# A change to a kernel

A Trainium2 kernel in raw Bass. Each change is traced through the code before it is run; then its result is given, and at the end why.

## The inputs

From the reference program:

~~~python
D_MODEL = 1024
BATCH = 1
SEQ = 512
DEPTH = 2
CHUNK = 64
Q_BLOCK = 128
D_RNN = 1024
N_RNN_BLOCKS = 8
RNN_BLOCK = D_RNN // N_RNN_BLOCKS
CONV_WIDTH = 4
LRU_C = 8.0
N_HEADS = 16
HEAD_DIM = 64
D_ATTN = N_HEADS * HEAD_DIM
D_FF = 2816
EPS = 1e-6
N_BRANCH = 2
OFF_LRU_X = 0
OFF_LRU_G = OFF_LRU_X + D_RNN
OFF_Q = OFF_LRU_G + D_RNN
OFF_K = OFF_Q + D_ATTN
OFF_V = OFF_K + D_ATTN
OFF_F = OFF_V + D_ATTN
OFF_GATE = OFF_F + N_HEADS
D_IN = OFF_GATE + N_BRANCH * D_MODEL
DEPTH_2 = 1
MEM_LEN = 256
NEG_INF = -1e30
CONV_WIDTH_2 = 512
CONV_KERNEL = 31
NSA_HEADS = 8
NSA_WIDTH = NSA_HEADS * HEAD_DIM
NSA_KV_GROUPS = 2
HEADS_PER_GROUP = NSA_HEADS // NSA_KV_GROUPS
KV_WIDTH = NSA_KV_GROUPS * HEAD_DIM
MIX_WIDTH = CONV_WIDTH_2 + NSA_WIDTH
ROT_DIM = HEAD_DIM // 4
ROPE_THETA = 500000.0
CMP_BLOCK = 32
CMP_STRIDE = 16
CMP_HIDDEN = 128
SEL_BLOCK = 64
N_SELECT = 16
N_LOCAL_SEL = 2
FORCED_SCORE = 1e9
WINDOW = 512
WIN_Q_BLOCK = 128
SEL_Q_CHUNK = 32
MEM_HEADS = 4
def setup_inputs(seed=0):
    out = dict(first_inputs(seed))
    for name, value in second_inputs(seed + 1).items():
        if name != "x":
            out[name + "_2"] = value
    return out
def setup_inputs(seed=0):
    import zlib
    import numpy as np
    out = dict(_drawn_inputs(seed))
    spreads = {}
    factors = {'g_ffn1': 4.264,
     'g_mix': 4.881,
     'b_gate': 8.0,
     'b_a': 8.0,
     'b_x': 8.0,
     'g_q': 8.0,
     'g_k': 8.0,
     'g_ffn2': 5.128,
     'mix_norm_g_2': 7.314,
     'conv_dw_b_2': 4.234,
     'conv_ln_g_2': 7.425,
     'conv_ln_b_2': 8.0,
     'cmp_pos_2': 8.0,
     'cmp_b1_2': 8.0,
     'cmp_b2_2': 8.0,
     'mem_q_norm_g_2': 8.0,
     'mem_kv_norm_g_2': 8.0,
     'peer_norm_g_2': 8.0,
     'peer_w_q_2': 4.932,
     'peer_sub_keys_2': 4.938,
     'peer_u_2': 5.479,
     'peer_v_2': 4.963,
     'final_norm_g_2': 2.819}
    for name, (base, spread) in spreads.items():
        noise = np.random.default_rng([zlib.crc32(name.encode()), seed]).standard_normal(out[name].shape)
        drawn = base * np.exp(spread * noise) if base else spread * noise
        out[name] = __import__('jax').numpy.asarray(drawn.astype(out[name].dtype))
    for name, factor in factors.items():
        out[name] = (out[name] * factor).astype(out[name].dtype)
    return out
~~~

## The kernel

This version passes the check below. Parts that the changes do not touch are left out, as marked.

~~~python
import numpy as np
import concourse.bass as bass
from concourse import mybir
from contextlib import ExitStack
F32 = mybir.dt.float32
F32R = mybir.dt.float32r
U32 = mybir.dt.uint32
I32 = mybir.dt.int32
ACT = mybir.ActivationFunctionType
ALU = mybir.AluOpType
AX = mybir.AxisListType
P = 128
# ... lines 13 to 24 left out
PRM = {}
# ... lines 26 to 75 left out
    def sem(self, name):
        if name not in self.sems:
            self.sems[name] = self.stack.enter_context(self.nc.semaphore(name))
        return self.sems[name]
# ... lines 80 to 84 left out
def carry_wait(c, eng):
    eng.sem_inc(c.sem("wait_carried"), 1)
# ... lines 87 to 103 left out
def act_split(c, act, t, p, loads):
    act.wait_ge(c.sem(f"w_loaded{p}"), loads * 16 + 16)
    act.wait_ge(c.sem("tile_done"), t + 1)
# ... lines 107 to 119 left out
def pe_pair_tile(c, pe, tile, XH, XL, width=S):
    pe.wait_ge(c.sem("w_split"), tile.t + 1)
    pe.wait_ge(c.sem("ps_done"), tile.n + 1)
# ... lines 123 to 128 left out
    last.then_inc(c.sem("tile_done"), 1)
# ... lines 130 to 162 left out
def pe_ffn(c, pe, cur, v):
# ... lines 164 to 166 left out
    for tile, k0 in down_tiles(pe, cur):
# ... lines 168 to 176 left out
        last.then_inc(c.sem("tile_done"), 1)
# ... lines 178 to 192 left out
def act_ffn(c, act, cur, v):
    for tile in tiles(act, cur, FC):
        act_next(c, act, tile)
        act.wait_ge(c.sem("tile_done"), tile.t + 3)
        s = tile.b // 2
        c.nc.scalar.activation(c.SIL[:, s, :], c.PB[:, tile.b, :], ACT.Silu).then_inc(c.sem("silu"), 1)
        act.wait_ge(c.sem("ps_done"), tile.n + 3)
# ... lines 200 to 204 left out
def dve_ffn(c, dve, cur, v):
    base = v * FC
    for tile in tiles(dve, cur, FC):
# ... lines 208 to 210 left out
        c.nc.vector.tensor_tensor(c.PROD[:, s, :], c.SIL[:, s, :], c.PB[:, tile.b + 1, :], ALU.mult)\
            .then_inc(c.sem("ps_done"), 1)
# ... lines 213 to 218 left out
    dve.wait_ge(c.sem("tile_done"), tile.t + 3)
# ... lines 220 to 226 left out
def pe_lru(c, pe, cur, l):
# ... lines 228 to 231 left out
    for tile in tiles(pe, cur, 1, 0):
# ... lines 233 to 236 left out
        for k, n, b in wax_pairs(cur):
            pe.wait_ge(c.sem("ps_done"), n + 1)
# ... lines 239 to 243 left out
        last.then_inc(c.sem("tile_done"), 1)
    cur.n += DC
    phase_end(c, pe, cur)
def act_lru(c, act, cur, l):
    for tile in tiles(act, cur, 4):
        act_next(c, act, tile)
        act.wait_ge(c.sem("tile_done"), tile.t + 3)
        for m in range(2):
            last = c.nc.scalar.activation(c.ZX[:, tile.k * 2 + m, 3:], c.PB[:, tile.b + m, :], ACT.Copy)
        last.then_inc(c.sem("ps_done"), 1)
    for tile in tiles(act, cur, 4):
        act_next(c, act, tile)
        act.wait_ge(c.sem("tile_done"), tile.t + 3)
        for m in range(2):
            last = c.nc.scalar.activation(c.LG[:, tile.k * 2 + m, :], c.PB[:, tile.b + m, :], ACT.Gelu_apprx_tanh)
        last.then_inc(c.sem("ps_done"), 1)
    act.wait_ge(c.sem("conv_out"), l + 1)
    c.nc.scalar.activation(c.YH[:, :, :], c.XR[:, :, :], ACT.Copy).then_inc(c.sem("conv_hi"), 1)
    for tile in tiles(act, cur, 1, 0):
        act_next(c, act, tile)
        for k, n, b in wax_pairs(cur):
            if k < DC - 1:
                act.wait_ge(c.sem("gates_full"), l * (DC - 1) + k + 1)
            else:
                act.wait_ge(c.sem("tile_done"), tile.t + 3)
            s = k % 2
            c.nc.scalar.activation(c.RG[:, s, 0, :], c.PB[:, b, :], ACT.Exp, bias=c.NBA[:, l, k:k + 1], scale=-1.0)
            c.nc.scalar.activation(c.RG[:, s, 1, :], c.PB[:, b + 1, :], ACT.Exp, bias=c.NBX[:, l, k:k + 1],
                                   scale=-1.0).then_inc(c.sem("ps_done"), 1)
# ... lines 273 to 282 left out
def dve_lru(c, dve, cur, l):
# ... lines 284 to 288 left out
    dve.wait_ge(c.sem("ps_done"), cur.base_n + (cur.n + 2))
# ... lines 290 to 306 left out
    for tile in tiles(dve, cur, 1, 0):
        dve_next(c, dve, tile)
        for k, n, b in wax_pairs(cur):
            s = k % 2
            dve.wait_ge(c.sem("ps_done"), n + 3)
# ... lines 312 to 339 left out
def act_gated(c, act, cur, l, branch):
    for tile in gated_tiles(act, cur):
        act_next(c, act, tile)
        if tile.gate:
            act.wait_ge(c.sem("tile_done"), tile.t + 3)
            act.wait_ge(c.sem("ps_done"), tile.n + 2)
# ... lines 346 to 349 left out
            last.then_inc(c.sem("ps_done"), 1)
# ... lines 351 to 359 left out
def dve_gated(c, dve, cur, l, branch):
    V = c.nc.vector
    for tile in gated_tiles(dve, cur):
        dve_next(c, dve, tile)
        if not tile.gate:
            dve.wait_ge(c.sem("ps_done"), tile.n + 2)
            dve.wait_ge(c.sem("tile_done"), tile.t + 3)
            if branch == 0:
                V.tensor_tensor(c.M[:, bass.ds(tile.pair * 2, 2), :], c.PB[:, tile.b:tile.b + 2, :],
                                c.SG[:, :, :], ALU.mult).then_inc(c.sem("ps_done"), 1)
            else:
                V.tensor_tensor(c.SG2[:, :, :], c.PB[:, tile.b:tile.b + 2, :], c.SG[:, :, :],
                                ALU.mult).then_inc(c.sem("ps_done"), 1)
# ... lines 373 to 388 left out
def dve_residual(c, dve, cur):
    for tile in tiles(dve, cur, 4):
        dve_next(c, dve, tile)
        dve.wait_ge(c.sem("tile_done"), tile.t + 3)
        xs = c.X[:, bass.ds(tile.k * 2, 2), :]
        c.nc.vector.tensor_tensor(xs, xs, c.PB[:, tile.b:tile.b + 2, :], ALU.add).then_inc(c.sem("ps_done"), 1)
# ... lines 395 to 401 left out
def pe_steps(c, pe, st):
    def scores(j):
        if j < len(st.steps):
            pe.wait_ge(c.sem("p_ready"), st.count + (j + 1))
            st.steps[j]["scores"](c.PB[:, 6 + j % 2, :]).then_inc(c.sem("s_ready"), 1)
    def turn(j):
        pe.wait_ge(c.sem("p_ready"), st.count + (j + 3))
        pe.wait_ge(c.sem("pt_copied"), st.count + (j + 1))
# ... lines 410 to 412 left out
        last.then_inc(c.sem("pt_ready"), 1)
    def product(j):
        step = st.steps[j]
        pe.wait_ge(c.sem("pt_copied"), st.count + (j + 3))
# ... lines 417 to 422 left out
        last.then_inc(c.sem("pv_done"), 1)
# ... lines 424 to 431 left out
def dve_steps(c, dve, st):
# ... lines 433 to 438 left out
    def copy(j):
        dve.wait_ge(c.sem("pt_ready"), st.count + (j + 3))
        dve.wait_ge(c.sem("pv_done"), st.count + (j + 1))
        bl = blocks(st.steps[j]["nk"])
        w = bl[0][1]
        c.nc.vector.tensor_copy(st.PT[:w, j % 2, :len(bl) * P], c.PB[:w, 4 + j % 2, :len(bl) * P])\
            .then_inc(c.sem("pt_copied"), 1)
# ... lines 446 to 452 left out
def act_steps(c, act, st):
    for j, step in enumerate(st.steps):
        nk = step["nk"]
        act.wait_ge(c.sem("m_ready"), st.count + (j + 1))
        act.wait_ge(c.sem("pt_ready"), st.count + (j + 1))
        c.nc.scalar.activation(st.PM[:, j % 2, :nk], c.PB[:, 6 + j % 2, :nk], ACT.Exp,
                               bias=c.NM[:, j % 2:j % 2 + 1], scale=1.0, accum_out=st.SUM[:, st.sums[j]:st.sums[j] + 1])\
            .then_inc(c.sem("p_ready"), 1)
# ... lines 461 to 465 left out
def pe_token_tile(c, pe, tile, XH, XL, tokens=S):
    pe.wait_ge(c.sem("w_split"), tile.t + 1)
    pe.wait_ge(c.sem("ps_done"), tile.n + 1)
# ... lines 469 to 475 left out
    last.then_inc(c.sem("tile_done"), 1)
def act_values(c, act, cur, V, width, tokens=S):
    for tile in tiles(act, cur, width // 256):
        act_next(c, act, tile)
        act.wait_ge(c.sem("tile_done"), tile.t + 3)
# ... lines 481 to 483 left out
        last.then_inc(c.sem("ps_done"), 1)
# ... lines 485 to 487 left out
def pe_forget(c, pe, cur):
    for tile in tiles(pe, cur, 1, 2):
        pe.wait_ge(c.sem("w_split"), tile.t + 1)
        pe.wait_ge(c.sem("ps_done"), tile.n + 1)
# ... lines 492 to 496 left out
        last.then_inc(c.sem("tile_done"), 1)
# ... lines 498 to 519 left out
def dve_forget(c, dve, cur, l):
    V = c.nc.vector
    F = c.FW
    for tile in tiles(dve, cur, 1, 2):
        dve_next(c, dve, tile)
        dve.wait_ge(c.sem("tile_done"), tile.t + 3)
        col = PRM["b_f"][0]
        V.tensor_scalar(F[:, 0, :], c.PB[:, tile.b, :], c.PR[:, l, col:col + 1], None, ALU.add)\
            .then_inc(c.sem("ps_done"), 2)
# ... lines 529 to 594 left out
    tile, before = Tile(cur, 0, PAIRS - 1, 1), Tile(cur, 0, PAIRS - 2, 1)
# ... lines 596 to 601 left out
def act_attention(c, act, cur, l):
# ... lines 603 to 605 left out
    def squares(tile):
        act.wait_ge(c.sem("tile_done"), tile.t + 3)
# ... lines 608 to 619 left out
def dve_attention(c, dve, cur, l):
# ... lines 621 to 632 left out
            col = PRM["g_k"][0]
            V.scalar_tensor_tensor(out=c.KZ[hh][own, :], in0=c.PB[own, b + 1, :], scalar=c.PR[own, l, col:col + 1],
                                   in1=c.RS2[own, 1, :], op0=ALU.mult, op1=ALU.mult)
            last = V.tensor_scalar(c.QZ[hh][other, :], c.CQ[other, :], c.HMASK[other, bass.ds(i * 2 + hh, 1)], None,
                                   ALU.mult)
        last.then_inc(c.sem("qk_ready"), 1)
    def attend(i, b, n):
        dve_steps(c, dve, Steps((base + i) * 8, [{"nk": P * qb + P} for hh, qb in JS], (c.PM, c.PT, c.SUM)))
        V.reciprocal(c.SUM[:, 0:8], c.SUM[:, 0:8])
        dve.drain()
        dve.wait_ge(c.sem("pv_done"), (base + i) * 8 + 10)
        V.tensor_tensor(c.OQ[:, :, :].rearrange("p q (h d) -> p (q h) d", h=2),
                        c.PB[:, b, :].rearrange("p (e d) -> p e d", d=HD),
                        c.SUM[:, 0:8].unsqueeze(2).to_broadcast([P, 8, HD]), ALU.mult).then_inc(c.sem("o_ready"), 1)
        dve.wait_ge(c.sem("ot_hi"), base + i + 1)
        V.tensor_tensor(c.YL[:, i, :], c.PB[:, b + 1, :], c.YH[:, i, :].bitcast(F32), ALU.subtract)\
            .then_inc(c.sem("ps_done"), 1)
    pair_schedule(c, dve, cur, "dve", norm, attend)
    phase_end(c, dve, cur)
CONSTS = {}
for _n, _w in (("ident", 128), ("ones", 128), ("ones_head", 128), ("causal", 128), ("head_mask", 16)):
    CONSTS[_n] = (sum(w for _, w in CONSTS.values()), _w)
NCONST = sum(w for _, w in CONSTS.values())
def constants():
    t = np.zeros((P, NCONST), np.float32)
    def put(name, a):
        at, w = CONSTS[name]
        t[:, at:at + w] = a
    i = np.arange(P)
    put("ident", np.eye(P))
    put("ones", 1.0)
    put("ones_head", (i[:, None] // HD == i[None, :] // HD))
    put("causal", np.where(i[None, :] <= i[:, None], 0.0, NEG))
    put("head_mask", (i[:, None] % 32 == np.arange(16)[None, :]))
    return t
def allocate(c):
    c.PB = c.stack.enter_context(c.nc.psum_tensor("PB", [P, 8, S], F32))
    c.X = c.sb("X", [P, DC, S])
    c.XH, c.XL = c.sb("XH", [P, DC, S], F32R), c.sb("XL", [P, DC, S], F32R)
    c.RAW = [c.sb(f"RAW{i}", [P, TILE]) for i in range(2)]
    c.WH = [c.sb(f"WH{i}", [P, TILE], F32R) for i in range(2)]
    c.WL = [c.sb(f"WL{i}", [P, TILE], F32R) for i in range(2)]
    c.PR = c.sb("PR", [P, LAYERS, NPRM])
    c.CT = c.sb("CT", [P, NCONST])
    for attr, name in (("IDENT", "ident"), ("ONES", "ones"), ("ONESB", "ones_head"), ("CAUSAL", "causal"),
                       ("HMASK", "head_mask")):
        at, w = CONSTS[name]
        setattr_free(c, attr, c.CT[:, at:at + w])
    c.EPSC = c.sb("EPSC", [P, 1])
    c.NBA, c.NBX = c.sb("NBA", [P, LAYERS, DC]), c.sb("NBX", [P, LAYERS, DC])
    c.SPP, c.SPN = c.sb("SPP", [P, LAYERS, DC]), c.sb("SPN", [P, LAYERS, DC])
    c.GQ8 = c.sb("GQ8", [P, LAYERS, 1])
    allocate2(c)
    c.NM, c.SUM = c.sb("NM", [P, 2]), c.sb("SUM", [P, 8])
    with ExitStack() as s:
        c.SQ = c.sb("SQ", [P, DC, S], F32, s)
        c.RS = c.sb("RS", [P, S], F32, s)
        c.LW = c.sb("LW", [P, 6, LAYERS, DC], F32, s)
    with ExitStack() as s:
        c.HH, c.HL = c.sb("HH", [P, FC, S], F32R, s), c.sb("HL", [P, FC, S], F32R, s)
        c.SIL, c.PROD = c.sb("SIL", [P, 2, S], F32, s), c.sb("PROD", [P, 2, S], F32, s)
    with ExitStack() as y:
        c.YH, c.YL = c.sb("YH", [P, DC, S], F32R, y), c.sb("YL", [P, DC, S], F32R, y)
        with ExitStack() as s:
            c.ZX = c.sb("ZX", [P, DC, S + 3], F32, s)
            c.XR, c.LG, c.AA = (c.sb(n, [P, DC, S], F32, s) for n in ("XR", "LG", "AA"))
            c.RG = c.sb("RG", [P, 2, 2, S], F32, s)
        c.M = c.sb("M", [P, DC, S], F32, y)
        with ExitStack() as s:
            c.SG, c.SG2 = c.sb("SG", [P, 2, S], F32, s), c.sb("SG2", [P, 2, S], F32, s)
        with ExitStack() as s:
            c.V = c.sb("V", [P, QB, D], F32, s)
            c.FW = c.sb("FW", [P, 5, S], F32, s)
            c.CQ = c.sb("CQ", [P, S], F32, s)
            c.KZ = [c.sb(f"KZ{i}", [P, S], F32, s) for i in range(2)]
            c.QZ = [c.sb(f"QZ{i}", [P, S], F32, s) for i in range(2)]
            c.SQ2, c.RS2 = c.sb("SQ2", [P, 2, S], F32, s), c.sb("RS2", [P, 2, S], F32, s)
            c.PM, c.PT = c.sb("PM", [P, 2, S], F32, s), c.sb("PT", [P, 2, S], F32, s)
            c.OQ = c.sb("OQ", [P, QB, P], F32, s)
    allocate2_arena(c)
def setattr_free(c, name, value):
    c.__dict__[name] = value
def sp_setup(c, sp, d):
    sp.dma_start(c.X[:, :, :], d["x"]).then_inc(c.sem("x_loaded"), 16)
    sp.dma_start(c.CT[:, :], d["consts"]).then_inc(c.sem("tables_loaded"), 16)
    sp.dma_start(c.PR[:, :, :], d["params"]).then_inc(c.sem("params_loaded"), 16)
    sp.dma_start(c.PR2[:, :], d["params2"]).then_inc(c.sem("params2_loaded"), 16)
    sp.dma_start(c.CT2[:, :], d["consts2"]).then_inc(c.sem("tables2_loaded"), 16)
def pe_setup(c, pe):
    for name in ("tile_done", "ps_done", "p_ready", "pt_copied", "pv_done", "pt_ready", "gm_full",
                 "gm_copied", "y_added"):
        pe.sem_inc(c.sem(name), 2)
    pe.wait_ge(c.sem("tables_loaded"), 16)
    pe.wait_ge(c.sem("tables2_loaded"), 16)
    pe.wait_ge(c.sem("params2_loaded"), 16)
def prm(c, name):
    at, w = PRM[name]
    return c.PR[:, :, at:at + w]
def act_setup(c, act):
    act.wait_ge(c.sem("lam_abs"), 1)
    c.nc.scalar.activation(c.LW[:, 1], c.LW[:, 1], ACT.Exp, scale=-1.0).then_inc(c.sem("lam_exp"), 1)
    act.wait_ge(c.sem("setup_done"), 1)
    act.wait_ge(c.sem("x_loaded"), 16)
def dve_setup(c, dve):
    V = c.nc.vector
    V.memset(c.EPSC[:, :], EPS)
    dve.wait_ge(c.sem("params_loaded"), 16)
    dve.wait_ge(c.sem("tables_loaded"), 16)
    dve.wait_ge(c.sem("tables2_loaded"), 16)
    dve.wait_ge(c.sem("params2_loaded"), 16)
    V.tensor_scalar(c.NBA[:, :, :], prm(c, "b_a"), -1.0, None, ALU.mult)
    V.tensor_scalar(c.NBX[:, :, :], prm(c, "b_x"), -1.0, None, ALU.mult)
    V.tensor_scalar(c.GQ8[:, :, :], prm(c, "g_q"), HD ** -0.5, None, ALU.mult)
    L = c.LW
    V.tensor_scalar(L[:, 0], prm(c, "lam"), -1.0, None, ALU.mult)
    dve.drain()
    V.tensor_tensor(L[:, 1], L[:, 0], prm(c, "lam"), ALU.max).then_inc(c.sem("lam_abs"), 1)
    V.tensor_scalar_max(L[:, 0], L[:, 0], 0.0)
    dve.wait_ge(c.sem("lam_exp"), 1)
    dve_log1p(c, dve, L[:, 1], L[:, 2], L[:, 3], L[:, 4])
    V.scalar_tensor_tensor(out=L[:, 0], in0=L[:, 4], scalar=2.0, in1=L[:, 0], op0=ALU.mult, op1=ALU.add)
    dve.drain()
    V.tensor_scalar(c.SPP[:, :, :], L[:, 0], 8.0, None, ALU.mult)
    V.tensor_scalar(c.SPN[:, :, :], L[:, 0], -8.0, None, ALU.mult)
    dve.drain().then_inc(c.sem("setup_done"), 1)
    dve.wait_ge(c.sem("x_loaded"), 16)
def pe_layer(c, pe, cur, l):
    pe_norm(c, pe, l * 3)
    pe.wait_ge(c.sem("xn_lo"), l * 3 + 1)
    carry_wait(c, pe)
    pe_ffn(c, pe, cur, l * 2)
    pe_norm(c, pe, l * 3 + 1)
    pe.wait_ge(c.sem("xn_lo"), l * 3 + 2)
    carry_wait(c, pe)
    pe_lru(c, pe, cur, l)
    pe_gated(c, pe, cur, c.YH, c.YL)
    pe_attention(c, pe, cur, l)
    pe_gated(c, pe, cur, c.YH, c.YL)
    pe_residual(c, pe, cur, c.YH, c.YL)
# ... lines 772 to 789 left out
def dve_layer(c, dve, cur, l):
    def gain(name):
        at = PRM[name][0]
        return lambda k: c.PR[:, l, at + k:at + k + 1]
# ... lines 794 to 809 left out
KEYS = 128
TOPK = 16
PH = 8
N_EXP = KEYS
TOK_BLOCK = 64
# ... lines 815 to 817 left out
NT = T_PEER + N_EXP
# ... lines 819 to 828 left out
def constants2():
    t = np.zeros((P, NCONST2), np.float32)
    def put(name, a):
        at, w = CONSTS2[name]
        t[:, at:at + w] = a
# ... lines 834 to 851 left out
def p2(c, name, a=0, n=None):
    at, w = PRM2[name]
    return c.PR2[:, at + a:at + (w if n is None else a + n)]
def c2(c, name):
    at, w = CONSTS2[name]
    return c.CT2[:, at:at + w]
# ... lines 858 to 922 left out
def pe_gate_tile(c, pe, tile):
    pe.wait_ge(c.sem("w_split"), tile.t + 1)
    pe.wait_ge(c.sem("ps_done"), tile.n + 1)
# ... lines 926 to 931 left out
    last.then_inc(c.sem("tile_done"), 1)
def pe_proj2(c, pe, cur):
# ... lines 934 to 951 left out
    for kv in range(2):
        for half in range(2):
# ... lines 954 to 956 left out
            if half == 0:
                pe.wait_ge(c.sem("ps_done"), cur.base_n + cur.n + kv + 1)
            WH = c.WH[tile.p][:, :].rearrange("p (r c) -> p r c", r=16)
            WL = c.WL[tile.p][:, :].rearrange("p (r c) -> p r c", r=16)
            for g in range(2):
                rows = slice(g * HD, g * HD + HD)
                for r in range(16):
                    row = half * 16 + r
                    first, last_one = half == 0 and r == 0, half == 1 and r == 15
                    at = kv * 32 + row
# ... lines 967 to 969 left out
                    last = mm3(c, c.PB[:, b + g, :32], WH[rows, r, :], WL[rows, r, :],
                               c.POSH[rows, at:at + 1].to_broadcast([HD, 32]),
                               c.POSL[rows, at:at + 1].to_broadcast([HD, 32]), False, last_one)
            last.then_inc(c.sem("tile_done"), 1)
# ... lines 974 to 990 left out
def act_proj2(c, act, cur):
# ... lines 992 to 996 left out
    for tile in tiles(act, cur, 4):
        act_next(c, act, tile)
        act.wait_ge(c.sem("tile_done"), tile.t + 3)
        act.wait_ge(c.sem("ps_done"), tile.n + 1)
        A.activation(c.SGB[:, tile.b // 2, :], c.PB[:, tile.b + 1, :], ACT.Sigmoid).then_inc(c.sem("sig_b"), 1)
    for tile in tiles(act, cur, 2):
        act_next(c, act, tile)
        act.wait_ge(c.sem("tile_done"), tile.t + 3)
        act.wait_ge(c.sem("ps_done"), tile.n + 2)
        A.activation(c.QRAW[:, tile.k * 2:tile.k * 2 + 2, :], c.PB[:, tile.b:tile.b + 2, :], ACT.Copy,
                     scale=HD ** -0.5).then_inc(c.sem("ps_done"), 1)
    for tile in tiles(act, cur, 1):
        act_next(c, act, tile)
        act.wait_ge(c.sem("tile_done"), tile.t + 3)
        A.activation(c.KVC[:, :, :S], c.PB[:, tile.b:tile.b + 2, :], ACT.Copy).then_inc(c.sem("ps_done"), 1)
# ... lines 1012 to 1014 left out
    for n in range(2):
        for tile in tiles(act, cur, 1):
            act_next(c, act, tile)
            act.wait_ge(c.sem("tile_done"), tile.t + 3)
            A.activation(c.T2[:, 2 * n:2 * n + 2, :], c.PB[:, tile.b:tile.b + 2, :], ACT.Copy)\
                .then_inc(c.sem("ps_done"), 1)
            act.drain().then_inc(c.sem("k_raw"), 1)
    for tile in tiles(act, cur, 1):
        act_next(c, act, tile)
        act.wait_ge(c.sem("tile_done"), tile.t + 3)
# ... lines 1025 to 1027 left out
        last.then_inc(c.sem("ps_done"), 1)
    for tile in tiles(act, cur, 1):
        act_next(c, act, tile)
        act.wait_ge(c.sem("tile_done"), tile.t + 3)
        A.activation(c.GT[:, :, :], c.PB[:, tile.b, :QB * 24].rearrange("p (t c) -> p t c", t=QB), ACT.Sigmoid)\
            .then_inc(c.sem("ps_done"), 1)
    for kv in range(2):
# ... lines 1035 to 1038 left out
        act.wait_ge(c.sem("tile_done"), tile.t + 3)
        b = 2 * ((cur.n + kv) % 2)
        A.activation(c.HDN[:, kv, :, :], c.PB[:, b:b + 2, :32], ACT.Gelu_apprx_tanh, bias=p2(c, "cmp_b1", kv, 1))\
            .then_inc(c.sem("ps_done"), 1)
# ... lines 1043 to 1082 left out
def dve_proj2(c, dve, cur):
# ... lines 1084 to 1090 left out
    for tile in tiles(dve, cur, 4):
        dve_next(c, dve, tile)
        dve.wait_ge(c.sem("sig_b"), tile.k + 1)
        V.tensor_tensor(c.UC[:, tile.k, CONV_K - 1:], c.PB[:, tile.b, :], c.SGB[:, tile.b // 2, :], ALU.mult)\
            .then_inc(c.sem("ps_done"), 1)
# ... lines 1096 to 1136 left out
            V.tensor_tensor(c.T2[:, 2 * n + g, :], c.T2[:, 2 * n + g, :], c.COS[:, :], ALU.mult)
        dve.drain()
        V.tensor_tensor(K[:, :, :], K[:, :, :], c.T2[:, 2 * n:2 * n + 2, :], ALU.add).then_inc(c.sem("k_done"), 1)
    for _ in range(4):
        tile = Tile(cur, 0, 0, 1)
        dve_next(c, dve, tile)
        cur.t += 1
        some()
    cur.n += 2
    while work:
        some()
    dve.drain().then_inc(c.sem("ln_in"), 1)
    dve.wait_ge(c.sem("cmp_out"), 1)
    V.tensor_scalar(c.KC[:, :, :], c.PB[:, 6, :64].rearrange("p (g c) -> p g c", g=2), p2(c, "cmp_b2k"), None, ALU.add)
    for g in range(2):
        V.tensor_tensor(c.VC[:N_CMP, g, :], c.PB[:N_CMP, 7, g * HD:g * HD + HD], p2(c, "cmp_b2v")[:N_CMP, :], ALU.add)
    dve.wait_ge(c.sem("ln_sum"), 1)
    for k in range(CC):
        V.scalar_tensor_tensor(out=c.YC[:, k, :], in0=c.PB[:, 4, :], scalar=-1.0 / 512, in1=c.YC[:, k, :],
                               op0=ALU.mult, op1=ALU.add)
    dve.drain()
    V.tensor_tensor(c.T2[:, :, :], c.YC[:, :, :], c.YC[:, :, :], ALU.mult).then_inc(c.sem("ln_in"), 1)
    dve.wait_ge(c.sem("ln_root"), 1)
    V.reciprocal(c.SGB[:, 0, :], c.SGB[:, 0, :])
    dve.drain()
    for k in range(CC):
        g = PRM2["ln_g"][0] + k
        V.scalar_tensor_tensor(out=c.YC[:, k, :], in0=c.YC[:, k, :], scalar=c.PR2[:, g:g + 1], in1=c.SGB[:, 0, :],
                               op0=ALU.mult, op1=ALU.mult)
    dve.drain()
    for k in range(CC):
        b = PRM2["ln_b"][0] + k
        last = V.tensor_scalar(c.YC[:, k, :], c.YC[:, k, :], c.PR2[:, b:b + 1], None, ALU.add)
    last.then_inc(c.sem("ln_out"), 1)
    dve.wait_ge(c.sem("conv2_hi"), 1)
    V.tensor_tensor(c.YL2[:, 0:CC, :], c.YC[:, :, :], c.YH2[:, 0:CC, :].bitcast(F32), ALU.subtract)
    phase_end(c, dve, cur)
BRANCH_STEPS = [(br, hh, qb) for br in range(3) for hh in range(2) for qb in range(QB)]
STEPS_LAYERS = LAYERS * PAIRS * 8
def nsa_nk(br, qb):
    return 32 if br == 0 else P * qb + P
def nsa_chunks(eng):
    with eng.Fori(0, 2) as g:
        with eng.Fori(0, 2) as i:
# ... lines 1181 to 1187 stand in the diff
        def step(br, hh, qb):
            nk = nsa_nk(br, qb)
            Q = (c.QZC if br == 0 else c.QZR)[hh]
            K = (c.KC, c.KS, c.KW)[br]
            def scores(SB):
                c.nc.tensor.matmul(SB[:, :nk], Q[:, qb * P:qb * P + P], K[:, g, :nk], start=True, stop=False)
                if br == 0:
                    return c.nc.tensor.matmul(SB[:, :32], c.IDENT[:, :], c2(c, "cmask")[:, qb * 32:qb * 32 + 32],
                                              start=False, stop=True)
                return c.nc.tensor.matmul(SB[:, nk - P:nk], c.IDENT[:, :], c.CAUSAL[:, :], start=False, stop=True)
            def values(kb):
                if br == 0:
                    return c.VC[:32, g, :]
                return c.VSW[:, kb, bass.ds(g * HD + (br - 1) * P, HD)]
            return {"nk": nk, "scores": scores, "values": values,
                    "out": c.PB[:, br, qb * P + hh * HD:qb * P + hh * HD + HD]}
        pe_steps(c, pe, Steps(ch * 24 + STEPS_LAYERS, [step(*x) for x in BRANCH_STEPS], (c.PM2, c.PT2, c.SUM2)))
        pe.wait_ge(c.sem("nsa_mixed"), ch + 1)
        for qb in range(QB):
            last = c.nc.tensor.transpose(c.PB[:, 3, qb * P:qb * P + P], c.OQ2[:, qb, :], c.IDENT[:, :])
        last.then_inc(c.sem("nsa_turned"), 1)
    phase_end(c, pe, cur)
def act_nsa(c, act, cur):
    flat = c.SUM2[:, :, :].rearrange("p b e -> p (b e)")
    for g, ch in nsa_chunks(act):
        act_steps(c, act, Steps(ch * 24 + STEPS_LAYERS, [{"nk": nsa_nk(br, qb)} for br, hh, qb in BRANCH_STEPS],
                                (c.PM2, c.PT2, flat), [br * 8 + qb * 2 + hh for br, hh, qb in BRANCH_STEPS]))
        act.wait_ge(c.sem("nsa_turned"), ch + 1)
        c.nc.scalar.activation(c.YH2[:, ch + CC, :], c.PB[:, 3, :], ACT.Copy).then_inc(c.sem("nsa_hi"), 1)
    phase_end(c, act, cur)
def dve_nsa(c, dve, cur):
    V = c.nc.vector
    for Z in c.QZR + c.QZC:
        V.memset(Z[:, :], 0.0)
    dve.drain()
    for g, ch in nsa_chunks(dve):
        dve.wait_ge(c.sem("q_rot"), ch + 1)
        V.tensor_tensor(c.OB2[:, :, :].rearrange("p a b -> p (a b)"), c.PB[:, 3, :], c.SIN[:, :], ALU.mult)
        V.tensor_tensor(c.OQ2[:, :, :].rearrange("p a b -> p (a b)"), c.QRAW[:, ch, :], c.COS[:, :], ALU.mult)
        dve.drain()
        for hh in range(2):
            own = slice(hh * HD, hh * HD + HD)
            V.tensor_copy(c.QZC[hh][own, :], c.QRAW[own, ch, :])
            last = V.tensor_tensor(c.QZR[hh][own, :], c.OQ2[own, :, :].rearrange("p a b -> p (a b)"),
                                   c.OB2[own, :, :].rearrange("p a b -> p (a b)"), ALU.add)
        last.then_inc(c.sem("q_ready"), 1)
        dve_steps(c, dve, Steps(ch * 24 + STEPS_LAYERS, [{"nk": nsa_nk(br, qb)} for br, hh, qb in BRANCH_STEPS],
# ... lines 1235 to 1237 left out
        for br in range(3):
            V.tensor_tensor(c.SUM2[:, br, :].rearrange("p (q h) -> p q h", h=2),
                            c.SUM2[:, br, :].rearrange("p (q h) -> p q h", h=2),
                            c.GT[:, :, bass.ds(ch * 6 + 2 * br, 2)], ALU.mult)
# ... lines 1242 to 1244 left out
        dve.wait_ge(c.sem("pv_done"), ch * 24 + (STEPS_LAYERS + 26))
# ... lines 1246 to 1255 left out
        dve.wait_ge(c.sem("nsa_hi"), ch + 1)
        V.tensor_tensor(c.YL2[:, ch + CC, :], c.PB[:, 3, :], c.YH2[:, ch + CC, :].bitcast(F32), ALU.subtract)\
            .then_inc(c.sem("nsa_out"), 1)
# ... lines 1259 to 1266 left out
def act_mem_kv(c, act, cur):
    for tile in tiles(act, cur, 4):
        act_next(c, act, tile)
        act.wait_ge(c.sem("tile_done"), tile.t + 3)
        c.nc.scalar.activation(c.MK[:, bass.ds(tile.k * 2, 2), :], c.PB[:, tile.b:tile.b + 2, :MEM], ACT.Copy)\
            .then_inc(c.sem("ps_done"), 1)
# ... lines 1273 to 1288 left out
                    last = c.nc.tensor.matmul(SB[:, :MEM], c.MQS[:, k, qb * P:qb * P + P],
                                              c.MK[:, bass.ds(h * 2 + k, 1), :].rearrange("p a b -> p (a b)"),
                                              start=k == 0, stop=k == 1)
                return last
            return {"nk": MEM, "scores": scores, "values": lambda kb: c.MV[:, kb, bass.ds(h * MHD, MHD)],
                    "out": c.PB[:, qb // 2, (qb % 2) * MHD:(qb % 2) * MHD + MHD]}
        pe_steps(c, pe, Steps(h * 4 + STEPS_NSA, [step(qb) for qb in range(QB)], (c.PM3, c.PT3, c.SUM3)))
        pe.wait_ge(c.sem("mo_ready"), h + 1)
        for k in range(2):
            for qb in range(QB):
                last = c.nc.tensor.transpose(c.PB[:, 2 + k, qb * P:qb * P + P], c.OQ3[:, qb, k * P:k * P + P],
                                             c.IDENT[:, :])
        last.then_inc(c.sem("mo_turned"), 1)
    phase_end(c, pe, cur)
def act_mem(c, act, cur):
    for tile in tiles(act, cur, 4):
        act_next(c, act, tile)
        act.wait_ge(c.sem("tile_done"), tile.t + 3)
        c.nc.scalar.activation(c.MQ[:, bass.ds(tile.k * 2, 2), :], c.PB[:, tile.b:tile.b + 2, :], ACT.Copy,
                               scale=MHD ** -0.5).then_inc(c.sem("ps_done"), 1)
    phase_end(c, act, cur)
    with act.Fori(0, MEM_H) as h:
        act_steps(c, act, Steps(h * 4 + STEPS_NSA, [{"nk": MEM}] * QB, (c.PM3, c.PT3, c.SUM3), list(range(QB))))
        act.wait_ge(c.sem("mo_turned"), h + 1)
        c.nc.scalar.activation(c.YH2[:, bass.ds(h * 2, 2), :], c.PB[:, 2:4, :], ACT.Copy).then_inc(c.sem("mo_hi"), 1)
    phase_end(c, act, cur)
def dve_mem(c, dve, cur):
    V = c.nc.vector
    for tile in tiles(dve, cur, 4):
        dve_next(c, dve, tile)
    phase_end(c, dve, cur)
    with dve.Fori(0, MEM_H) as h:
        V.tensor_copy(c.MQS[:, :, :], c.MQ[:, bass.ds(h * 2, 2), :]).then_inc(c.sem("mq_ready"), 1)
        dve_steps(c, dve, Steps(h * 4 + STEPS_NSA, [{"nk": MEM}] * QB, (c.PM3, c.PT3, c.SUM3)))
        V.reciprocal(c.SUM3[:, :], c.SUM3[:, :])
        dve.drain()
        dve.wait_ge(c.sem("pv_done"), h * 4 + (STEPS_NSA + 6))
        V.tensor_tensor(c.OQ3[:, :, :], c.PB[:, 0:2, :].rearrange("p b (q d) -> p (b q) d", q=2),
                        c.SUM3[:, :].unsqueeze(2).to_broadcast([P, QB, MHD]), ALU.mult).then_inc(c.sem("mo_ready"), 1)
        dve.wait_ge(c.sem("mo_hi"), h + 1)
        V.tensor_tensor(c.YL2[:, bass.ds(h * 2, 2), :], c.PB[:, 2:4, :],
                        c.YH2[:, bass.ds(h * 2, 2), :].bitcast(F32), ALU.subtract)
        dve.drain()
    phase_end(c, dve, cur)
def pe_choose(c, pe, cur):
# ... lines 1334 to 1340 stand in the diff
                                          c.SK[:, bass.ds(tile.k * 2 + m, 1), :].rearrange("p a b -> p (a b)"),
                                          start=True, stop=True)
        last.then_inc(c.sem("key_scores"), 1)
    pe.wait_ge(c.sem("chosen"), 1)
    for n, src in enumerate((c.RI1, c.RI2, c.RGT)):
        for tb in range(QB):
            last = c.nc.tensor.transpose(c.PB[:, n, tb * P:tb * P + P], src[:, tb, :], c.IDENT[:, :])
    last.then_inc(c.sem("turned"), 1)
    phase_end(c, pe, cur)
def act_choose(c, act, cur):
# ... lines 1351 to 1361 stand in the diff
        c.nc.scalar.activation(c.BV[:, :, :], c.BV[:, :, :], ACT.Exp).then_inc(c.sem("best_exp"), 1)
    act.wait_ge(c.sem("turned"), 1)
    for n, dst in enumerate((c.IT1, c.IT2, c.GTT)):
        c.nc.scalar.activation(dst[:, :], c.PB[:, n, :], ACT.Copy)
    phase_end(c, act, cur)
def dve_top16(c, dve, values, index, src):
    V = c.nc.vector
    n = src.shape[-1]
    V.max(values[:, 0:8], src)
    dve.drain()
    V.max_index(index[:, 0:8], values[:, 0:8], src)
    V.match_replace(c.SC2[:, :n], values[:, 0:8], src, -3.0e38)
    dve.drain()
    V.max(values[:, 8:16], c.SC2[:, :n])
    dve.drain()
    V.max_index(index[:, 8:16], values[:, 8:16], c.SC2[:, :n])
def dve_choose(c, dve, cur):
    V = c.nc.vector
# ... lines 1380 to 1386 stand in the diff
                dve_top16(c, dve, c.TV[:, m, tb, :], c.TI[:, m, tb, :], c.SC[:, m, tb, :])
        dve.drain().then_inc(c.sem("top_done"), 1)
        V.tensor_copy(c.TF[:, :, :, :], c.TI[:, :, :, :])
        V.tensor_tensor(c.CAND[:, :, :].rearrange("p t (a b) -> p t a b", a=TOPK),
                        c.TV[:, 0, :, :].unsqueeze(3).to_broadcast([P, QB, TOPK, TOPK]),
                        c.TV[:, 1, :, :].unsqueeze(2).to_broadcast([P, QB, TOPK, TOPK]), ALU.add)
        dve.drain()
        for tb in range(QB):
            dve_top16(c, dve, c.BV[:, tb, :], c.BI[:, 0, tb, :], c.CAND[:, tb, :])
        dve.drain()
        V.tensor_copy(c.GS[:, 0, :], c.BV[:, :, 0])
        V.tensor_scalar(c.BI[:, 1], c.BI[:, 0], 4, None, ALU.logical_shift_right)
        V.tensor_scalar(c.BI[:, 2], c.BI[:, 0], 15, None, ALU.bitwise_and)
        dve.drain()
        V.tensor_tensor(c.BV[:, :, :], c.BV[:, :, :], c.GS[:, 0, :].unsqueeze(2).to_broadcast([P, QB, TOPK]),
                        ALU.subtract).then_inc(c.sem("best_centred"), 1)
        V.tensor_copy(c.BF[:, :, :, :], c.BI[:, 1:3])
        dve.drain()
        at = tile.k * TOPK
        for m, R in enumerate((c.RI1, c.RI2)):
            V.tensor_tensor(c.EQ[:, :, :, :], c.BF[:, m].unsqueeze(3).to_broadcast([P, QB, TOPK, TOPK]),
                            iota16.unsqueeze(1).unsqueeze(1).to_broadcast([P, QB, TOPK, TOPK]), ALU.is_equal)
            dve.drain()
            V.tensor_tensor(c.EQ[:, :, :, :], c.EQ[:, :, :, :],
                            c.TF[:, m].unsqueeze(2).to_broadcast([P, QB, TOPK, TOPK]), ALU.mult)
            dve.drain()
            V.reduce_sum(R[:, :, bass.ds(at, TOPK)], c.EQ[:, :, :, :], axis=AX.X)
            dve.drain()
        dve.wait_ge(c.sem("best_exp"), tile.k + 1)
        V.reduce_sum(c.GS[:, 1, :], c.BV[:, :, :], axis=AX.X)
        dve.drain()
        V.reciprocal(c.GS[:, 1, :], c.GS[:, 1, :])
        dve.drain()
        V.tensor_tensor(c.RGT[:, :, bass.ds(at, TOPK)], c.BV[:, :, :],
                        c.GS[:, 1, :].unsqueeze(2).to_broadcast([P, QB, TOPK]), ALU.mult)
        dve.drain()
    dve.drain().then_inc(c.sem("chosen"), 1)
    phase_end(c, dve, cur)
GROUPS = S // 4
BLOCKS = S // TOK_BLOCK
PER_BLOCK = TOK_BLOCK // 4
def pe_gates(c, pe, cur):
    with pe.Fori(0, GROUPS // 2) as i:
        for j in range(2):
            pe.wait_ge(c.sem("hot_ready"), i * 2 + (j + 1))
            pe.wait_ge(c.sem("gm_copied"), i * 2 + (j + 1))
            for q in range(4):
                last = c.nc.tensor.matmul(c.PB[:, j, q * P:q * P + P], c.OA[j][:, q, :], c.OB[j][:, q, :],
                                          start=True, stop=True)
            last.then_inc(c.sem("gm_full"), 1)
    phase_end(c, pe, cur)
# ... lines 1438 to 1444 stand in the diff
                                       c.PB[:, q % 2, :].rearrange("p (t e) -> p t e", t=4), ACT.Copy)\
                    .then_inc(c.sem("gm_copied"), 1)
            act.drain()
# ... lines 1448 to 1454 stand in the diff
    iota = c2(c, "iota")
    with dve.Fori(0, GROUPS // 2) as i:
        for j in range(2):
            dve.wait_ge(c.sem("gm_full"), i * 2 + (j + 1))
            for q in range(4):
                tok = i * 8 + (4 * j + q)
                V.tensor_scalar(c.OA[j][:, q, :], iota, c.IT1[:, bass.ds(tok, 1)], c.GTT[:, bass.ds(tok, 1)],
                                ALU.is_equal, ALU.mult)
                last = V.tensor_scalar(c.OB[j][:, q, :], iota, c.IT2[:, bass.ds(tok, 1)], None, ALU.is_equal)
            last.then_inc(c.sem("hot_ready"), 1)
    phase_end(c, dve, cur)
def expert_blocks(eng, body):
    body(0, 0, True, False)
    with eng.Fori(0, (N_EXP - 2) // 2) as i:
        for j in (1, 2):
            body(i * 2 + j, j % 2, False, False)
    body(N_EXP - 1, (N_EXP - 1) % 2, False, True)
def pe_experts(c, pe, cur):
    T = c.nc.tensor
    def act_in(e, s):
        p = (T_PEER + s) % 2
        W = [x[p][:, :D].rearrange("p (k c) -> p k c", k=DC) for x in (c.WH, c.WL)]
        for k in range(DC):
            last = mm3(c, c.PB[:, s, :], W[0][:, k, :], W[1][:, k, :], c.XH[:, k, :], c.XL[:, k, :],
                       k == 0, k == DC - 1)
        last.then_inc(c.sem("a_done"), 1)
    def body(e, s, first, final):
        if first:
            pe.wait_ge(c.sem("w_split"), T_PEER + 1)
            act_in(e, s)
        if not final:
            pe.wait_ge(c.sem("u_split"), e + 1)
            if not first:
                pe.wait_ge(c.sem("gelu"), e)
            act_in(e + 1, 1 - s)
        pe.wait_ge(c.sem("w_split"), e + (T_PEER + 1))
        pe.wait_ge(c.sem("wg_split"), e + 1)
        p = (T_PEER + s) % 2
        W = [x[p][:, D:] for x in (c.WH, c.WL)]
        for r in range(4):
            m = 4 + r
            pe.wait_ge(c.sem("y_added"), e * 4 + (r + 1))
            mm3(c, c.PB[:, 2 + r % 2, :], W[0][:, m * P:m * P + P], W[1][:, m * P:m * P + P],
                c.WGH[:, s, :], c.WGL[:, s, :], True, True).then_inc(c.sem("y_part"), 1)
            last = mm3(c, c.PB[:, 4 + r, :], W[0][:, r * P:r * P + P], W[1][:, r * P:r * P + P],
                       c.WGH[:, s, :], c.WGL[:, s, :], first, final)
        last.then_inc(c.sem("y_done"), 1)
    expert_blocks(pe, body)
def act_experts(c, act, cur):
    A = c.nc.scalar
    def body(e, s, first, final):
        p = (T_PEER + 1 + s) % 2
        if not final:
            act.wait_ge(c.sem(f"w_loaded{p}"), (e + (T_PEER + 1 - p)) * 8 + 16)
            if not first:
                act.wait_ge(c.sem("a_done"), e)
            A.activation(c.WH[p][:, :D], c.RAW[p][:, :D], ACT.Copy).then_inc(c.sem("u_hi"), 1)
        act.wait_ge(c.sem("a_done"), e + 1)
# ... lines 1513 to 1523 stand in the diff
    V = c.nc.vector
    V.memset(c.YACC[:, :, :], 0.0)
    def add(e_before, r):
        dve.wait_ge(c.sem("y_part"), e_before * 4 + (r + 1))
        V.tensor_tensor(c.YACC[:, r, :], c.YACC[:, r, :], c.PB[:, 2 + r % 2, :], ALU.add)\
            .then_inc(c.sem("y_added"), 1)
    def body(e, s, first, final):
        p = (T_PEER + 1 + s) % 2
        if not final:
            dve.wait_ge(c.sem("u_hi"), e + 1)
            V.tensor_tensor(c.WL[p][:, :D], c.RAW[p][:, :D], c.WH[p][:, :D].bitcast(F32), ALU.subtract)\
                .then_inc(c.sem("u_split"), 1)
        dve.wait_ge(c.sem("gelu"), e + 1)
        dve.wait_ge(c.sem(f"gm_loaded{s}"), (e - s) * 8 + 16)
        V.tensor_tensor(c.WG[:, s, :], c.AG[:, s, :], c.GM[s][:, :], ALU.mult).then_inc(c.sem("wg_ready"), 1)
        if not first:
            add(e - 1, 0)
            add(e - 1, 1)
        dve.wait_ge(c.sem("wg_hi"), e + 1)
        V.tensor_tensor(c.WGL[:, s, :], c.WG[:, s, :], c.WGH[:, s, :].bitcast(F32), ALU.subtract)\
            .then_inc(c.sem("wg_split"), 1)
        if not first:
            add(e - 1, 2)
            add(e - 1, 3)
        if not final:
            dve.wait_ge(c.sem("v_hi"), e + 1)
            V.tensor_tensor(c.WL[p][:, D:], c.RAW[p][:, D:], c.WH[p][:, D:].bitcast(F32), ALU.subtract)\
                .then_inc(c.sem("w_split"), 1)
    expert_blocks(dve, body)
    for r in range(4):
        add(N_EXP - 1, r)
# ... lines 1555 to 1561 stand in the diff
    def load(e, s, wait):
        if wait:
# ... lines 1564 to 1570 stand in the diff
        for s in range(2):
            load(i * 2 + s, s, True)
V2 = 3 * LAYERS
PH2 = LAYERS * PHASES_LAYER
def pe_second(c, pe, cur, stop=99):
    def norm(v, width=S):
        pe_norm(c, pe, V2 + v, width)
        pe.wait_ge(c.sem("xn_lo"), V2 + v + 1)
    norm(0)
    pe_proj2(c, pe, cur)
    pe_nsa(c, pe, cur)
    pe_residual(c, pe, cur, c.YH2, c.YL2)
    norm(1, MEM)
    pe_mem_kv(c, pe, cur)
    norm(2)
    pe_mem(c, pe, cur)
    pe_residual(c, pe, cur, c.YH2, c.YL2)
    norm(3)
    pe.wait_ge(c.sem("sk_loaded"), 16)
    pe_choose(c, pe, cur)
    pe_gates(c, pe, cur)
    pe_experts(c, pe, cur)
    phase_end(c, pe, cur)
    pe_norm(c, pe, V2 + 4)
def act_second(c, act, cur, gm):
    def norm(v, X=None, width=S):
        act_norm(c, act, V2 + v, c.X if X is None else X, c.XH, width)
        act.wait_ge(c.sem("xn_lo"), V2 + v + 1)
    norm(0)
    act_proj2(c, act, cur)
    act_nsa(c, act, cur)
    act_residual(c, act, cur)
    act.wait_ge(c.sem("mem_loaded"), 16)
    norm(1, c.MEMX, MEM)
    act_mem_kv(c, act, cur)
    norm(2)
    act_mem(c, act, cur)
    act_residual(c, act, cur)
    norm(3)
    act_choose(c, act, cur)
    act_gates(c, act, cur, gm)
    act_experts(c, act, cur)
    phase_end(c, act, cur)
    act_norm(c, act, V2 + 4, c.X, None)
def dve_second(c, dve, cur):
# ... lines 1616 to 1692 left out
def by_columns(w, at, n=256):
    return w[:, at:at + n].reshape(w.shape[0] // P, P, n).transpose(1, 0, 2).reshape(P, -1)
# ... lines 1695 to 1742 left out
def second_tiles(a):
    w = a["w_in_2"][0]
    A, B, Q, KC_, VC_, KS_, VS_, KW_, VW_, G = np.cumsum([0, 512, 512, 512, 128, 128, 128, 128, 128, 128])
    def doubled(at):
        g = w[:, at:at + P].reshape(D, 2, 1, HD)
# ... lines 1748 to 1808 left out
~~~

## The check

Each version is built for the chip and then run in the instruction-level simulator with its race detector on. The run must end, and the outputs must be finite and agree with the reference within bounds. A version can fail by a data race, a semaphore race, a deadlock, NaN or inf, wrong values, a read of memory that it has not written, or a refusal by the build. The simulator fills memory that was never written with NaN and refuses most reads of bytes that still belong to an earlier tile.

## Change 1, to the kernel above

~~~diff
--- before.py
+++ after.py
@@ -1181,7 +1181,7 @@
             yield g, g * 2 + i
 def pe_nsa(c, pe, cur):
     for g, ch in nsa_chunks(pe):
-        pe.wait_ge(c.sem("nsa_out"), ch)
+        pe.wait_ge(c.sem("nsa_out"), ch + 1)
         c.nc.tensor.matmul(c.PB[:, 3, :], c2(c, "rot"), c.QRAW[:, ch, :], start=True, stop=True)\
             .then_inc(c.sem("q_rot"), 1)
         pe.wait_ge(c.sem("q_ready"), ch + 1)
@@ -1334,7 +1334,7 @@
     for tile in tiles(pe, cur, PH):
         pe_pair_tile(c, pe, tile, c.XH, c.XL)
         pe.wait_ge(c.sem("pq_ready"), tile.k + 1)
-        pe.wait_ge(c.sem("ps_scores"), tile.k)
+        pe.wait_ge(c.sem("ps_scores"), tile.k + 1)
         for m in range(2):
             for tb in range(QB):
                 last = c.nc.tensor.matmul(c.PB[:, 4 + m, tb * P:tb * P + P], c.QP[:, m, tb * P:tb * P + P],
@@ -1351,11 +1351,11 @@
     for tile in tiles(act, cur, PH):
         act_next(c, act, tile)
         act.wait_ge(c.sem("tile_done"), tile.t + 3)
-        act.wait_ge(c.sem("key_scores"), tile.k)
+        act.wait_ge(c.sem("key_scores"), tile.k + 1)
         c.nc.scalar.activation(c.QP[:, :, :], c.PB[:, tile.b:tile.b + 2, :], ACT.Copy).then_inc(c.sem("ps_done"), 1)
         act.drain().then_inc(c.sem("pq_ready"), 1)
-        act.wait_ge(c.sem("key_scores"), tile.k + 1)
-        act.wait_ge(c.sem("top_done"), tile.k)
+        act.wait_ge(c.sem("key_scores"), tile.k + 2)
+        act.wait_ge(c.sem("top_done"), tile.k + 1)
         c.nc.scalar.activation(c.SC[:, :, :, :].rearrange("p m t k -> p m (t k)"), c.PB[:, 4:6, :], ACT.Copy)\
             .then_inc(c.sem("ps_scores"), 1)
         act.wait_ge(c.sem("best_centred"), tile.k + 1)
@@ -1380,7 +1380,7 @@
     iota16 = c2(c, "iota")[:, 0:TOPK]
     for tile in tiles(dve, cur, PH):
         dve_next(c, dve, tile)
-        dve.wait_ge(c.sem("ps_scores"), tile.k + 1)
+        dve.wait_ge(c.sem("ps_scores"), tile.k + 2)
         carry_wait(c, dve)
         for m in range(2):
             for tb in range(QB):
@@ -1438,7 +1438,7 @@
 def act_gates(c, act, cur, gm):
     with act.Fori(0, BLOCKS // 2) as i:
         for s in range(2):
-            act.wait_ge(c.sem(f"gm_stored{s}"), i * 16)
+            act.wait_ge(c.sem(f"gm_stored{s}"), i * 16 + 16)
             for q in range(PER_BLOCK):
                 act.wait_ge(c.sem("gm_full"), (i * 2 + s) * PER_BLOCK + (q + 3))
                 c.nc.scalar.activation(c.STG[s][:, :, q * 4:q * 4 + 4].rearrange("p e t -> p t e"),
@@ -1448,7 +1448,7 @@
             act.dma_start(gm[:, :, bass.ds((i * 2 + s) * TOK_BLOCK, TOK_BLOCK)], c.STG[s][:, :, :])\
                 .then_inc(c.sem(f"gm_stored{s}"), 16)
     for s in range(2):
-        act.wait_ge(c.sem(f"gm_stored{s}"), BLOCKS // 2 * 16)
+        act.wait_ge(c.sem(f"gm_stored{s}"), BLOCKS // 2 * 16 + 16)
     phase_end(c, act, cur)
 def dve_gates(c, dve, cur):
     V = c.nc.vector
@@ -1513,11 +1513,11 @@
         A.activation(c.AG[:, s, :], c.PB[:, s, :], ACT.Gelu_apprx_tanh).then_inc(c.sem("gelu"), 1)
         act.wait_ge(c.sem("wg_ready"), e + 1)
         if not first:
-            act.wait_ge(c.sem("y_done"), e - 1)
+            act.wait_ge(c.sem("y_done"), e)
         A.activation(c.WGH[:, s, :], c.WG[:, s, :], ACT.Copy).then_inc(c.sem("wg_hi"), 1)
         if not final:
             if not first:
-                act.wait_ge(c.sem("y_done"), e)
+                act.wait_ge(c.sem("y_done"), e + 1)
             A.activation(c.WH[p][:, D:], c.RAW[p][:, D:], ACT.Copy).then_inc(c.sem("v_hi"), 1)
     expert_blocks(act, body)
 def dve_experts(c, dve, cur):
@@ -1555,7 +1555,7 @@
     dve.drain()
     for m in range(4):
         V.tensor_tensor(c.X[:, 4 + m, :], c.X[:, 4 + m, :], c.YACC[:, m, :], ALU.add)
-    dve.wait_ge(c.sem("y_done"), N_EXP)
+    dve.wait_ge(c.sem("y_done"), N_EXP + 1)
     for m in range(4):
         V.tensor_tensor(c.X[:, m, :], c.X[:, m, :], c.PB[:, 4 + m, :], ALU.add)
 def pool_gate_loads(c, pool, gm):
@@ -1564,7 +1564,7 @@
             pool.wait_ge(c.sem("wg_ready"), e - 1)
         pool.dma_start(c.GM[s][:, :], gm[:, e, :]).then_inc(c.sem(f"gm_loaded{s}"), 16)
     for s in range(2):
-        pool.wait_ge(c.sem(f"gm_stored{s}"), BLOCKS // 2 * 16)
+        pool.wait_ge(c.sem(f"gm_stored{s}"), BLOCKS // 2 * 16 + 16)
     load(0, 0, False)
     load(1, 1, False)
     with pool.Fori(1, N_EXP // 2) as i:
~~~

### Trace

1. The diff, hunk by hunk, in order.
 - `pe_nsa`: the wait on `nsa_out` goes from `ch` to `ch + 1`. It guards the matmul that writes `c.PB[:, 3, :]`.
 - `pe_choose`: the wait on `ps_scores` goes from `tile.k` to `tile.k + 1`. It guards banks 4 and 5.
 - `act_choose`: the waits on `key_scores` go to `tile.k + 1` and `tile.k + 2`, and `top_done` to `tile.k + 1`. Buffers are `c.QP`, `c.SC`, banks 4 and 5.
 - `dve_choose`: `ps_scores` goes to `tile.k + 2`, before reads of `c.SC`.
 - `act_gates`: `gm_stored{s}` goes to `i * 16 + 16` in the loop, and by 16 at the end. Buffer is `c.STG[s]`.
 - `act_experts`: both `y_done` waits rise by one, guarding `c.WGH` and `c.WH`.
 - `dve_experts`: the last `y_done` wait becomes `N_EXP + 1`, before reads of banks 4 to 7.
 - `pool_gate_loads`: `gm_stored{s}` rises by 16 before the loads from `gm`.
 No increment, operand, shape or buffer changes.

2. Is some starting increment already present that the raised thresholds would match? `pe_setup` has the list `"tile_done", "ps_done", "p_ready", "pt_copied", "pv_done", "pt_ready", "gm_full", "gm_copied", "y_added"`, each raised by 2 with `pe.sem_inc(c.sem(name), 2)`. That explains waits such as `tile.t + 3` and `i * 2 + (j + 1)`. None of `nsa_out`, `ps_scores`, `key_scores`, `top_done`, `gm_stored0/1` or `y_done` is in that list, and the diff adds no line to it. `carry_wait` raises only `wait_carried`. On the printed lines these six kinds start at 0.

3. Could an unseen line raise them? The version before the change gives counts to test this. The last wait there is `dve.wait_ge(c.sem("y_done"), N_EXP)`, followed by reads of `c.PB[:, 4 + m, :]`. `pe_experts` raises `y_done` once per body, so 128 bodies give exactly 128. With a hidden extra 1, that wait would pass after 127 bodies. The preceding `y_part` waits cover the last expert only up to the matmul group of `2 + r % 2` at r = 3; the group into bank 7 comes after it in PE order and would be unordered with the read. So the passing code agrees with a start of 0 for `y_done`. Likewise `act.wait_ge(c.sem("key_scores"), tile.k + 1)` must be met by the matmuls of tile k itself before banks 4 and 5 are copied, which needs a start of 0. The seeds are not there for these two.

4. `pe_nsa`, first trip. `nsa_chunks` yields `g * 2 + i`, so ch runs 0, 1, 2, 3. At ch = 0 PE now stands at `pe.wait_ge(c.sem("nsa_out"), 1)`. The printed increment is in `dve_nsa`, at the end of a trip: `V.tensor_tensor(c.YL2[:, ch + CC, :], ...).then_inc(c.sem("nsa_out"), 1)`. The question is whether DVE can reach that line at ch = 0 without PE. It first meets `dve.wait_ge(c.sem("q_rot"), ch + 1)`, which needs 1. `q_rot` is raised by the matmul directly behind the PE wait. PE issues its stream in order, so that matmul is not started.

5. ACT as a possible way out at ch = 0. `act_nsa` enters `act_steps`, which waits on `m_ready`; DVE's side of the steps sits behind the same `q_rot` wait. Later ACT waits on `nsa_turned`, which PE raises at the end of its own trip. `nsa_hi` follows that. So PE waits on DVE's `nsa_out`, and DVE waits on PE's `q_rot`: a closed cycle, with `nsa_out` = 0 and `q_rot` = 0. Could an earlier phase have raised `nsa_out`? Before `pe_nsa` in `pe_second` stand only `norm(0)` and `pe_proj2`; the printed parts of `pe_proj2`, `act_proj2` and `dve_proj2` do not name it. For contrast, the old threshold of 0 passes at once on trip 0; at ch = 3 the old code asked for 3 and had exactly 3 completed trips, while the new one asks for 4 and the fourth is the trip being started.

6. `choose`, k = 0, had the kernel come this far. ACT waits for `key_scores` >= 1 before it writes `c.QP` and raises `pq_ready`. PE raises `key_scores` after `pe.wait_ge(c.sem("pq_ready"), 1)`. That is a second cycle on the printed lines. PE also waits for `ps_scores` >= 1, which ACT raises only after copying the scores. The last tile, k = 7, would have DVE ask `ps_scores` for 9 where 8 are produced.

7. `gates`, i = 0, s = 0. ACT waits for `gm_stored0` >= 16, and the DMA that raises it by 16 is issued by ACT itself later in that same body. The Trainium skill's DMA page says a DMA's semaphore is complete at the full 16, so each store gives one 16; with BLOCKS = 8 there are four stores per s, 64 in all, and the final waits of ACT and Pool now ask for 80. These also cannot be met from a start of 0.

8. `experts`. At e = 1 ACT asks `y_done` for 1 before writing `c.WGH`, which body 0 on PE supplies; that alone is stricter but attainable. It then asks for `y_done` >= 2 before `v_hi`, while PE's body 1 needs `w_split` and `wg_split`; `wg_hi` precedes that second wait, and the `w_split` needed by body 1 comes from body 0, so PE body 1 may still finish. At the end DVE asks for 129 from 128 bodies and stalls for good.

9. Other kinds of failure. No access moves and no wait is weakened, so the diff opens no new race; no operand changes legality. The first fault met is the `nsa_out` wait at ch = 0, certain on every schedule, with several similar ones behind it. The one reservation is a starting increment in left-out lines, which step 3 excludes for `y_done` and `key_scores` by count. The forecast is that PE and DVE stop for ever at the start of the second block's attention.

Verdict before the run: it deadlocks (chance of passing: 3 in 100).

### Result

The version deadlocked.

~~~text
DeadlockException: Deadlock detected!
simulate(): machine quiescent with 6 timeline(s) still parked — deadlock:
  Core 0: DVE waits for PE, PE waits for DVE.
  The program has branches, so an instruction said to be still to come may never run.
  Core 0: DVE is stuck at I-10079 (TensorTensor, kernel.py:1225): q_rot (Sem149) is 0 and must be >= 1. PE I-4325 (Matmult, kernel.py:1185) would add 1, but comes 1 instruction after I-11254, where PE is stuck.
  Core 0: PE is stuck at I-11254 (FusedRegOps, just before kernel.py:1185): nsa_out (Sem148) is 0 and must be >= 1. DVE I-10310 (TensorTensor, kernel.py:1257) would add 1, but comes 129 instructions after I-10079, where DVE is stuck.
  Core 0: SP is stuck at I-11189 (FusedRegOps, just before kernel.py:91): w_split (Sem107) is 232 and must be >= 233. DVE I-10338 (TensorTensor, kernel.py:110) would add 1, but comes 139 instructions after I-10079, where DVE is stuck; 14 more instructions would add to it.
  Core 0: PL is stuck at I-108 (DMACopy, kernel.py:1638): phase_done (Sem110) is 57 and must be >= 63. ACT I-7542 (Drain) would add 1, but comes 79 instructions after I-7409, where ACT is stuck; 26 more instructions would add to it.
  Core 0: ACT is stuck at I-7409 (EventSemaphore, just before kernel.py:458): m_ready (Sem187) is 128 and must be >= 129. DVE I-10103 (TensorReduce, kernel.py:437) would add 1, but comes 10 instructions after I-10079, where DVE is stuck; 27 more instructions would add to it.
~~~

## Trying a fix

Steps 2, 4 and 5 found it: Sem148 `nsa_out` and Sem149 `q_rot` both stay 0, each needing 1, at kernel.py:1185 and 1225. The raised thresholds lack their starting counts. `pe_setup` must supply all seven, including those of steps 6 to 8.

~~~diff
--- before.py
+++ after.py
@@ -723,4 +723,8 @@
                  "gm_copied", "y_added"):
         pe.sem_inc(c.sem(name), 2)
+    for name in ("nsa_out", "ps_scores", "key_scores", "top_done", "y_done"):
+        pe.sem_inc(c.sem(name), 1)
+    for name in ("gm_stored0", "gm_stored1"):
+        pe.sem_inc(c.sem(name), 16)
     pe.wait_ge(c.sem("tables_loaded"), 16)
     pe.wait_ge(c.sem("tables2_loaded"), 16)
~~~

Every raised wait regains its old distance: 1 for five semaphores and 16 for each `gm_stored`. The final counts become 9 for `ps_scores`, 80 for each `gm_stored` and 129 for `y_done`. Each first trip counts the seed before a further increment can race with it. The remaining risks are a left-out wait on one of these names that was not raised, and a refusal of an engine increment on the DMA semaphores `gm_stored0` and `gm_stored1`; both seem small. Chance of passing: 88 in 100.

The patched version passed the check.

The run confirms that the seeds in `pe_setup` clear all these waits. It does not test each seed alone, nor a chip. The patch cures the fault and gives up nothing of the change. "Each first trip counts the seed before a further increment can race with it" is false for `y_done`: PE's body 0 may raise it before ACT's first wait. That is safe, since PE raises it after its own seed.

## Why change 1 failed

An in-order stream must not wait for an increment that depends on its own later instruction; the code and the message both show this. Before the change each reuse wait asked only for trips already finished, so a start of 0 was enough. A chip would hang too (not run); the Trainium skill's page on debugging hangs lists unsatisfiable semaphore waits as a cause.

The trace in hindsight. The forecast was right. Step 4 decided it, by the exact cycle in the message.

Step 8 is false in "PE body 1 may still finish". At e = 1, r = 2, PE needs `y_added` 4 + 2 + 1 = 7. The seed of 2 plus four adds of expert 0 gives 6. The seventh is add(1, 0) in DVE's body 2, behind `v_hi` >= 2, which ACT withholds until `y_done` >= 2. That is a further cycle (not run), so the stall at 129 would not be reached.

Steps 2 and 5 rested on left-out lines; the printed `nsa_out` value of 0 settles that doubt for this semaphore. The later faults of steps 6 to 8 were not run by themselves; the patched version seeds all their semaphores, and it passed.

To carry over. When wait thresholds are shifted by a constant, check that each semaphore gets a matching starting increment. Otherwise run the first trips by hand and see whether the needed increment lies behind the wait itself, and compare each last wait with the total that is raised.
